# A change to a kernel

A Trainium2 kernel in Tile. Each change is traced through the code before it is run; then its result is given, and at the end why.

## The inputs

From the reference program:

~~~python
D_MODEL = 2048
BATCH = 1
SEQ = 512
DEPTH = 1
CONV_WIDTH = D_MODEL // 2
CONV_K = 3
HEAD_DIM = 128
ATTN_WIDTH = D_MODEL // 2
N_HEADS = ATTN_WIDTH // HEAD_DIM
D_FF = 4 * D_MODEL
BLOCK_Q = 128
EPS = 1e-6
SPLIT_SIZES = (CONV_WIDTH, CONV_WIDTH, CONV_WIDTH,
               ATTN_WIDTH, ATTN_WIDTH, ATTN_WIDTH,
               N_HEADS, D_MODEL, D_MODEL)
IN_COLS = sum(SPLIT_SIZES)
SPLIT_POINTS = tuple(int(v) for v in np.cumsum(SPLIT_SIZES)[:-1])
kernel_name = "hybrid_conv_fox_gated_block"
_drawn_inputs = setup_inputs
def setup_inputs(seed: int = 0) -> dict:
    key = jax.random.key(seed)
    ks = jax.random.split(key, 14)
    nrm = jax.random.normal
    x = nrm(ks[0], (BATCH, SEQ, D_MODEL), jnp.float32)
    g_mix = 1.0 + 0.02 * nrm(ks[1], (DEPTH, D_MODEL), jnp.float32)
    w_in = nrm(ks[2], (DEPTH, D_MODEL, IN_COLS), jnp.float32) * D_MODEL ** -0.5
    b_f = 2.0 + 0.5 * nrm(ks[3], (DEPTH, N_HEADS), jnp.float32)
    b_gate = 0.02 * nrm(ks[4], (DEPTH, 2 * D_MODEL), jnp.float32)
    conv_w = nrm(ks[5], (DEPTH, CONV_K, CONV_WIDTH), jnp.float32) * CONV_K ** -0.5
    w_conv_out = nrm(ks[6], (DEPTH, CONV_WIDTH, D_MODEL), jnp.float32) * CONV_WIDTH ** -0.5
    w_attn_out = nrm(ks[7], (DEPTH, ATTN_WIDTH, D_MODEL), jnp.float32) * ATTN_WIDTH ** -0.5
    w_mix_out = nrm(ks[8], (DEPTH, D_MODEL, D_MODEL), jnp.float32) * D_MODEL ** -0.5
    g_mlp = 1.0 + 0.02 * nrm(ks[9], (DEPTH, D_MODEL), jnp.float32)
    w_ff1 = nrm(ks[10], (DEPTH, D_MODEL, D_FF), jnp.float32) * D_MODEL ** -0.5
    w_ff2 = nrm(ks[11], (DEPTH, D_FF, D_MODEL), jnp.float32) * D_FF ** -0.5
    g_final = 1.0 + 0.02 * nrm(ks[12], (D_MODEL,), jnp.float32)
    return {"x": x, "g_mix": g_mix, "w_in": w_in, "b_f": b_f, "b_gate": b_gate,
            "conv_w": conv_w, "w_conv_out": w_conv_out, "w_attn_out": w_attn_out,
            "w_mix_out": w_mix_out, "g_mlp": g_mlp, "w_ff1": w_ff1, "w_ff2": w_ff2,
            "g_final": g_final}
def setup_inputs(seed=0):
    import zlib
    import numpy as np
    out = dict(_drawn_inputs(seed))
    spreads = {}
    factors = {'g_mix': 2.867, 'b_gate': 8.0, 'g_mlp': 11.716, 'g_final': 8.474}
    for name, (base, spread) in spreads.items():
        noise = np.random.default_rng([zlib.crc32(name.encode()), seed]).standard_normal(out[name].shape)
        drawn = base * np.exp(spread * noise) if base else spread * noise
        out[name] = __import__('jax').numpy.asarray(drawn.astype(out[name].dtype))
    for name, factor in factors.items():
        out[name] = (out[name] * factor).astype(out[name].dtype)
    return out
~~~

## The kernel

This version passes the check below.

~~~python
from contextlib import ExitStack
import concourse.bass as bass
import concourse.tile as tile
from concourse import mybir
from concourse._compat import with_exitstack
from concourse.masks import make_identity
F32 = mybir.dt.float32
F32R = mybir.dt.float32r
BF16 = mybir.dt.bfloat16
AF = mybir.ActivationFunctionType
ALU = mybir.AluOpType
AX = mybir.AxisListType
P = 128
S = 512
D = 2048
KT = D // P
NT = S // P
HS = S // 2
CW = D // 2
CT = CW // P
AW = D // 2
NH = AW // P
DFF = 4 * D
EPS = 1e-6
NEG = -1.0e30
COL_K, COL_Q = 3 * CW + AW, 3 * CW
COL_AV = 3 * CW + 2 * AW
COL_F = COL_AV + AW
COL_GC = COL_F + NH
COL_GA = COL_GC + D
VW = AW // 4
V1W = (AW // 2 + NH) // 2
QSCALE = float(P) ** -0.5
WBUF, SHIFT, PAD = 33 * 64, 16, 16
ORDER = ("A11", "A12", "S4", "S2", "S3", "S1", "A22")
PLACE = {"A11": 0, "A12": 1, "S4": 2, "S2": 3, "S1": 4, "S3": 5, "A22": 6}
@with_exitstack
def tile_hybrid_block(ctx: ExitStack, tc, x, g_mix, w_in, b_f, b_gate, conv_w, w_conv_out,
                      w_attn_out, w_mix_out, g_mlp, w_ff1, w_ff2, g_final, out):
    nc = tc.nc
    x, out = x[0], out[0]
    w_in, w_conv_out, w_attn_out, w_mix_out = w_in[0], w_conv_out[0], w_attn_out[0], w_mix_out[0]
    w_ff1, w_ff2 = w_ff1[0], w_ff2[0]
    const = ctx.enter_context(tc.tile_pool(name="const", bufs=1))
    stat = ctx.enter_context(tc.tile_pool(name="stat", bufs=2))
    main = ctx.enter_context(tc.tile_pool(name="main", bufs=1))
    pp = ExitStack()
    psum = pp.enter_context(tc.tile_pool(name="psum", bufs=1, space=bass.MemoryType.PSUM, reuse_waits="tile"))
    dram = ctx.enter_context(tc.tile_pool(name="dram", bufs=1, space=bass.MemoryType.DRAM))
    def phase(name):
        return tc.tile_pool(name=name, bufs=1, reuse_waits="tile")
    def bank(i, name):
        return psum.tile([P, S], F32, tag=f"p{i}", name=name)
    def pair(i, dt, name):
        return main.tile([P, 2, D], dt, tag=f"t{i}", name=name)
    def otile(shape, name, dt=F32):
        return main.tile(shape, dt, tag="o", name=name, bufs=5)
    v_d = dram.tile([NT, P, AW], F32, name="v_d")
    kq_d = dram.tile([2, NH, P, S], F32, name="kq_d")
    z_d = dram.tile([3, CT, P, S], F32, name="z_d")
    g_d = dram.tile([2, KT, P, S], F32, name="g_d")
    y_d = dram.tile([CT, P, S], F32, name="y_d")
    a_d = dram.tile([CT, P, S], F32, name="a_d")
    x1_d = dram.tile([NT, P, D], F32, name="x1_d")
    c_d = [dram.tile([P, 2, HS], F32, name=f"c_d{i}") for i in range(DFF // S)]
    s_d = [dram.tile([P, 7, 2, 4, HS], F32, name=f"s_d{i}") for i in range(DFF // 1024)]
    warm = const.tile([P, 1], F32, name="warm")
    nc.vector.memset(warm, 0.0)
    nc.scalar.activation(out=warm, in_=warm, func=AF.Square)
    ident = const.tile([P, P], F32, name="ident")
    make_identity(nc, ident)
    mhalf = const.tile([P, 1], F32, name="mhalf")
    nc.gpsimd.memset(mhalf, -0.5)
    NV = 4 * KT + 3 * CT
    cols = const.tile([P, NV], F32, name="cols")
    bf = const.tile([P, NH], F32, name="bf")
    fl = const.tile([P, NT, NH], F32, name="fl")
    gmixT, gmlpT = cols[:, 0:KT], cols[:, KT:2 * KT]
    bgT = cols[:, 2 * KT:4 * KT]
    cwT = cols[:, 4 * KT:]
    def split(src, hi, lo):
        nc.scalar.activation(out=hi, in_=src, func=AF.Copy)
        nc.vector.tensor_tensor(out=lo, in0=src, in1=hi.bitcast(F32), op=ALU.subtract)
    def sub(out, a, b):
        nc.vector.tensor_tensor(out=out, in0=a, in1=b, op=ALU.subtract)
    def add(out, a, b):
        nc.vector.tensor_tensor(out=out, in0=a, in1=b, op=ALU.add)
    def parts(shape, at=0):
        q, w = shape[1:]
        return tuple(main.tile([P, WBUF], F32R, tag=tag, name=tag, bufs=2)[:, at:at + q * w]
                     .rearrange("p (q c) -> p q c", q=q) for tag in ("th", "tl"))
    otile([P, 2, V1W], "lay")
    for i in range(4):
        main.tile([P, KT // 2, V1W], F32, tag=f"x{i}", name="lay")
    main.tile([P, PAD], F32, tag="pad", name="lay")
    parts([P, 4, S])
    for i in range(7):
        pair(i, F32, "lay")
    def mm_cols(ps, Sx, hi, lo, first):
        ps = ps[0].rearrange("p (j s) -> p j s", j=2)
        nq = hi.shape[1]
        for part in range(2):
            for q in range(nq):
                Sh, Sl = Sx(q)
                for j in range(2):
                    o, js = ps[:, j, :], slice(j * P, (j + 1) * P)
                    if part == 0:
                        nc.tensor.matmul(o, hi[:, q, js], Sh, start=first and q == 0 and j == 0, stop=False,
                                         skip_group_check=True)
                        nc.tensor.matmul(o, hi[:, q, js], Sl, start=False, stop=False, skip_group_check=True)
                    else:
                        nc.tensor.matmul(o, lo[:, q, js], Sh, start=False, stop=q == nq - 1, skip_group_check=True)
    def mm_rows(ps, Sx, hi, lo, first):
        nq, w = hi.shape[1], hi.shape[2]
        for b in range(2):
            o = ps[b][:, :w] if len(ps) == 2 else ps[0][:, b * w:(b + 1) * w]
            begin = first and (b == 0 or len(ps) == 2)
            ts = slice(b * P, (b + 1) * P)
            for part in range(2):
                for q in range(nq):
                    Sh, Sl = (e[:, ts] for e in Sx(q))
                    if part == 0:
                        nc.tensor.matmul(o, Sh, hi[:, q, :], start=begin and q == 0, stop=False, skip_group_check=True)
                        nc.tensor.matmul(o, Sl, hi[:, q, :], start=False, stop=False, skip_group_check=True)
                    else:
                        nc.tensor.matmul(o, Sh, lo[:, q, :], start=False, stop=q == nq - 1, skip_group_check=True)
    def moving(t):
        return lambda q: (t[:, 0, q, :], t[:, 1, q, :])
    free, later = [0, 1, 2, 3], []
    class Group:
        def __init__(self, view, c1, c2, w, ST, mm, banks, put, scale=1.0):
            self.view, self.cs, self.w, self.ST, self.mm, self.banks = view, (c1, c2), w, ST, mm, banks
            self.put, self.scale, self.at = put, scale, {}
        def load(self, i, j):
            t = main.tile([P, KT // 2, self.w], F32, tag=f"x{free[0]}", name=f"x{i}{j}")
            self.at[i, j] = free.pop(0)
            c = self.cs[j]
            src = self.view[:, c:c + self.w].rearrange("(q two p) c -> two p q c", two=2, p=P)
            nc.sync.dma_start(out=t, in_=src[i])
            return t
        def acc(self, which):
            return [bank(i, which) for i in self.banks["abcd".index(which)]]
        def run(self, ps, n, src, first):
            hi, lo = parts([P, KT // 2, self.w], SHIFT if self.w == HS else 0)
            split(src, hi, lo)
            self.mm(ps, self.ST(n), hi, lo, first)
        def snap(self, ps, scale=1.0):
            s = otile([P, 2, self.w], "o")
            if len(ps) == 1:
                nc.scalar.activation(out=s, in_=ps[0][:, :2 * self.w].rearrange("p (b c) -> p b c", b=2), func=AF.Copy,
                                     scale=scale)
            else:
                for b in range(2):
                    nc.scalar.activation(out=s[:, b, :], in_=ps[b][:, :self.w], func=AF.Copy, scale=scale)
            return s
        def plus(self, s, ps, scale=1.0):
            if len(ps) == 1:
                pairs = [(s, ps[0][:, :2 * self.w].rearrange("p (b c) -> p b c", b=2))]
            else:
                pairs = [(s[:, b, :], ps[b][:, :self.w]) for b in range(2)]
            for o, p in pairs:
                if scale == 1.0:
                    add(o, p, o)
                else:
                    nc.vector.scalar_tensor_tensor(out=o, in0=p, scalar=scale, in1=o, op0=ALU.mult, op1=ALU.add)
        def done(self, *ij):
            free.append(self.at.pop(ij))
        def head(self, keep=False):
            X = self.X = {}
            X[0, 0], X[1, 0] = self.load(0, 0), self.load(1, 0)
            self.a = self.acc("a")
            self.run(self.a, "A11", X[0, 0], True)
            s1 = self.snap(self.a)
            b = self.acc("b")
            self.run(b, "A12", X[1, 0], True)
            self.plus(s1, b)
            if not keep:
                self.done(0, 0)
                self.done(1, 0)
            self.put(0, 0, s1)
        def tail(self):
            if self.at:
                X = self.X
            else:
                X = {(i, 0): self.load(i, 0) for i in range(2)}
            X[0, 1], X[1, 1] = self.load(0, 1), self.load(1, 1)
            a = self.a
            c = self.acc("c")
            self.run(c, "S4", X[1, 1], True)
            while later:
                later.pop(0)()
            sub(X[0, 0], X[0, 1], X[0, 0])
            sub(X[0, 1], X[1, 1], X[0, 1])
            sub(X[1, 1], X[1, 1], X[0, 0])
            self.run(a, "S2", X[1, 1], False)
            sub(X[1, 0], X[1, 0], X[1, 1])
            self.done(1, 1)
            s2 = self.snap(a)
            d = self.acc("d")
            self.run(d, "S3", X[0, 1], True)
            self.done(0, 1)
            d1 = self.snap(d, self.scale)
            self.run(a, "S1", X[0, 0], False)
            self.done(0, 0)
            s4 = self.snap(a, self.scale)
            add(d1, d1, s4)
            self.put(1, 1, d1)
            self.plus(s4, c, self.scale)
            self.put(0, 1, s4)
            self.run(d, "A22", X[1, 0], False)
            self.done(1, 0)
            self.plus(s2, d)
            self.put(1, 0, s2)
    def eights(t, w=S):
        return tuple(t[:, e].rearrange("p (k s) -> p k s", s=w) for e in range(2))
    def wchunk(view, k0, c0, slot):
        raw = main.tile([P, 4, S], F32, tag=f"x{slot}", name="raw")
        nc.sync.dma_start(out=raw, in_=view[k0 * P:(k0 + 4) * P, c0:c0 + S].rearrange("(q p) c -> p q c", p=P))
        hi, lo = parts([P, 4, S])
        split(raw, hi, lo)
        return hi, lo
    turns = [0]
    def slot(slots):
        turns[0] += 1
        return slots[turns[0] % len(slots)]
    def gemm_t(view, kt, c0, act, banks, consume, slots=(0, 3, 2)):
        ps = [bank(i, "pt") for i in banks]
        for k0 in range(0, kt, 4):
            hi, lo = wchunk(view, k0, c0, slot(slots))
            for j in range(4):
                js = slice(j * P, (j + 1) * P)
                for q in range(4):
                    k = k0 + q
                    xh, xl = act(k)
                    nc.tensor.matmul(ps[j], hi[:, q, js], xh, start=k == 0, stop=False)
                    nc.tensor.matmul(ps[j], hi[:, q, js], xl, start=False, stop=False)
                    nc.tensor.matmul(ps[j], lo[:, q, js], xh, start=False, stop=k == kt - 1)
        for j in range(4):
            consume(j, ps[j])
    def mm3(ps, xh, xl, hi, lo, first, last):
        nc.tensor.matmul(ps, xh, hi, start=first, stop=False)
        nc.tensor.matmul(ps, xh, lo, start=False, stop=False)
        nc.tensor.matmul(ps, xl, hi, start=False, stop=last)
    def gemm_n(view, kt, c0, act, banks, consume, toks=range(NT), slots=(0, 3, 2), between={}):
        ps = {t: bank(i, "pn") for t, i in zip(toks, banks)}
        for k0 in range(0, kt, 4):
            hi, lo = wchunk(view, k0, c0, slot(slots))
            for t in toks:
                for q in range(4):
                    xh, xl = act(k0 + q, t)
                    mm3(ps[t], xh, xl, hi[:, q, :], lo[:, q, :], k0 + q == 0, k0 + q == kt - 1)
            between.get(k0 // 4, lambda: None)()
        for t in toks:
            consume(t, ps[t])
    def rstd_of(part):
        v = stat.tile([P, 1], F32, tag="v", name="v")
        nc.vector.tensor_reduce(out=v, in_=part, axis=AX.X, op=ALU.add)
        r = stat.tile([P, 1], F32, tag="r", name="r")
        nc.gpsimd.tensor_tensor(out=r, in0=v, in1=mhalf, op=ALU.pow)
        return r
    def square_part(src, part, junk):
        nc.scalar.activation(out=junk, in_=src, func=AF.Square, scale=D ** -0.5, accum_out=part)
    class Quarters:
        def __init__(self, ph, gT):
            self.gT = gT
            self.ST = {}
            for n in ("A11", "A12"):
                self.tiles(n)
            self.h1 = self.quad(pair(PLACE["S1"], F32, "h1"))
            self.h2 = self.quad(ph.tile([P, 2, D], F32, tag="h", name="h2"))
            self.H = {(0, 0): self.h1[:, 1], (1, 0): self.h1[:, 0], (0, 1): self.h2[:, 1], (1, 1): self.h2[:, 0]}
        def moving(self, n):
            return moving(self.ST[n])
        def quad(self, t):
            return t.rearrange("p e (q s) -> p e q s", q=KT // 2)
        def tiles(self, n):
            self.ST[n] = self.quad(pair(PLACE[n], F32R, n))
        def put(self, n, src, ts=slice(0, HS)):
            split(src[:, :, ts], self.ST[n][:, 0, :, ts], self.ST[n][:, 1, :, ts])
        def block(self, xt, part, t):
            r = rstd_of(part)
            i, ts = t // 2, slice(t % 2 * P, (t % 2 + 1) * P)
            dg = const.tile([P, P], F32, tag="dg", name="dg", bufs=2)
            nc.vector.tensor_scalar(out=dg, in0=ident, scalar1=r, scalar2=None, op0=ALU.mult)
            for c in range(4):
                pt = bank(6 + c % 2, "ptr")
                for k in range(4):
                    nc.tensor.matmul(pt[:, k * P:(k + 1) * P], xt[:, (4 * c + k) * P:(4 * c + k + 1) * P], dg,
                                     start=True, stop=True)
                p2 = pt.rearrange("p (q two b) -> p two q b", two=2, b=P)
                g2 = self.gT[:, 4 * c:4 * c + 4].rearrange("p (q two) -> p two q", two=2)
                for par in range(2):
                    nc.vector.tensor_tensor(out=self.H[i, par][:, 2 * c:2 * c + 2, ts], in0=p2[:, par],
                                            in1=g2[:, par].unsqueeze(2).to_broadcast([P, 2, P]), op=ALU.mult)
            if i == 0:
                self.put("A11", self.H[0, 0], ts)
                self.put("A12", self.H[0, 1], ts)
            else:
                self.put("A22", self.H[1, 1], ts)
        def sums(self):
            H = self.H
            add(H[1, 1], H[1, 0], H[1, 1])
            sub(H[1, 0], H[0, 0], H[1, 0])
            sub(H[0, 0], H[1, 1], H[0, 0])
            sub(H[0, 1], H[0, 1], H[0, 0])
            for n, h in (("S4", (0, 1)), ("S2", (0, 0)), ("S3", (1, 0)), ("S1", (1, 1))):
                self.tiles(n)
                self.put(n, H[h])
    ph = ExitStack()
    px = ph.enter_context(phase("px"))
    xin = []
    xp = [pair(2 + i, F32, "xn") for i in range(2)]
    for t in range(NT):
        h = xp[t // 2][:, t % 2]
        n = 4 if t == 0 else 2
        for i in range(n):
            nc.sync.dma_start(out=h[:, i * D // n:(i + 1) * D // n], in_=x[t * P:(t + 1) * P, i * D // n:(i + 1) * D // n])
        xin.append(h)
        if t == 0:
            rows = main.tile([NV, P], F32, tag="x3", name="rows")
            r0 = 0
            for src, n in ((g_mix[0], KT), (g_mlp[0], KT), (b_gate[0], 2 * KT)):
                nc.scalar.dma_start(out=rows[r0:r0 + n, :], in_=src.rearrange("(k p) -> k p", p=P))
                r0 += n
            nc.scalar.dma_start(out=rows[r0:r0 + 3 * CT, :], in_=conv_w[0].rearrange("j (k p) -> (j k) p", p=P))
            nc.scalar.dma_start(out=bf, in_=b_f.to_broadcast([P, NH]))
            pv = bank(7, "pv")
            nc.tensor.transpose(pv[:, :NV], rows, ident[:NV, :NV])
            nc.vector.tensor_copy(cols, pv[:, :NV])
    ss1 = const.tile([P, NT, 5], F32, name="ss1")
    nc.vector.memset(ss1[:, :, 4:5], EPS)
    Q1 = Quarters(px, gmixT)
    junk = pair(6, F32, "junk")[:, 1]
    def squares(t):
        for i in range(4):
            square_part(xin[t][:, i * S:(i + 1) * S], ss1[:, t, i:i + 1], junk[:, i * S:(i + 1) * S])
    for t in (0, 1):
        squares(t)
        Q1.block(xin[t], ss1[:, t, :], t)
    for t in (2, 3):
        squares(t)
    Q1.tiles("A22")
    for t in (2, 3):
        Q1.block(xin[t], ss1[:, t, :], t)
    def store_v(c0, w):
        def put(i, j, v):
            c = c0 + j * w
            n = min(w, AW - c)
            nc.sync.dma_start(out=v_d[2 * i:2 * i + 2, :, c:c + n].rearrange("t p c -> p t c"), in_=v[:, :, :n])
            if n < w:
                add(fl[:, 2 * i:2 * i + 2, :], v[:, :, n:], bf.unsqueeze(1).to_broadcast([P, 2, NH]))
        return put
    def store_kq(hp):
        def put(i, j, v):
            nc.sync.dma_start(out=kq_d[j, 2 * hp:2 * hp + 2, :, i * HS:(i + 1) * HS].rearrange("b p c -> p b c"), in_=v)
        return put
    cV = COL_AV + AW // 2
    gV1 = Group(w_in, cV, cV + V1W, V1W, Q1.moving, mm_rows, ((0, 1), (2, 3), (6, 7), (4, 5)), store_v(AW // 2, V1W))
    gV0 = Group(w_in, COL_AV, COL_AV + VW, VW, Q1.moving, mm_rows, ((4,), (3,), (6,), (7,)), store_v(0, VW))
    def kq(hp, banks):
        return Group(w_in, COL_K + hp * HS, COL_Q + hp * HS, HS, Q1.moving, mm_cols, banks, store_kq(hp), QSCALE)
    def steady(n):
        return ((2 + n % 2,), (3 - n % 2,), (0,), (1,))
    def whole(g):
        g.head(True)
        g.tail()
    heads = [gV0] + [kq(hp, ((a,), (3,), (6,), (7,))) for hp, a in enumerate((0, 1, 2, 5))]
    for g in heads:
        g.head()
    Q1.sums()
    ph.close()
    for g in heads:
        g.tail()
    whole(gV1)
    ph = ExitStack()
    pb = ph.enter_context(phase("pb"))
    def at(name, shape=None, dt=F32):
        return pb.tile(shape or [P, S], dt, tag="at", name=name, bufs=6)
    fa = const.tile([P, NT, NH], F32, name="fa")
    nc.scalar.activation(out=fa, in_=fl, func=AF.Abs)
    nc.scalar.activation(out=fa, in_=fa, func=AF.Exp, scale=-1.0)
    nc.scalar.activation(out=fa, in_=fa, func=AF.Ln, bias=1.0)
    lf = const.tile([P, NT, NH], F32, name="lf")
    nc.vector.tensor_scalar(out=lf, in0=fl, scalar1=0.0, scalar2=None, op0=ALU.min)
    nc.vector.tensor_tensor(out=lf, in0=lf, in1=fa, op=ALU.subtract)
    ut = at("ut")
    nc.gpsimd.memset(ut, 1.0)
    nc.gpsimd.affine_select(out=ut[:, :P], in_=ut[:, :P], compare_op=ALU.is_ge, fill=0.0, base=0,
                            pattern=[[1, P]], channel_multiplier=-1)
    pc = bank(4, "pc")
    for t in range(NT):
        nc.tensor.matmul(pc[:NH, t * P:], lf[:, t, :], ut[:, :S - t * P], start=(t == 0), stop=(t == NT - 1))
    ncT = at("ncT", [NH, S])
    nc.vector.tensor_scalar(out=ncT, in0=pc[:NH, :], scalar1=-1.0, scalar2=None, op0=ALU.mult)
    pcn = bank(5, "pcn")
    for t in range(NT):
        nc.tensor.transpose(pcn[:, t * NH:(t + 1) * NH], ncT[:, t * P:(t + 1) * P], ident[:NH, :NH])
    cn = const.tile([P, NT, NH], F32, name="cn")
    nc.vector.tensor_scalar(out=cn.rearrange("p t h -> p (t h)"), in0=pcn[:, :NT * NH], scalar1=-1.0, scalar2=None,
                            op0=ALU.mult)
    identb = const.tile([P, P], BF16, name="identb")
    nc.vector.tensor_copy(identb, ident)
    maskb = const.tile([P, P], BF16, name="maskb")
    nc.gpsimd.memset(maskb, 0.0)
    nc.gpsimd.affine_select(out=maskb, in_=maskb, compare_op=ALU.is_ge, fill=NEG, base=0,
                            pattern=[[-1, P]], channel_multiplier=1)
    cparts = pb.tile([96, S], BF16, name="cparts")
    nc.gpsimd.memset(cparts, 0.0)
    c1 = at("c1", [NH, S])
    nc.vector.tensor_copy(cparts[0:NH, :], ncT)
    nc.vector.tensor_tensor(out=c1, in0=ncT, in1=cparts[0:NH, :], op=ALU.subtract)
    nc.vector.tensor_copy(cparts[32:32 + NH, :], c1)
    c1b = at("c1b", [NH, S], BF16)
    nc.vector.tensor_copy(c1b, c1)
    c2 = at("c2", [NH, S])
    nc.vector.tensor_tensor(out=c2, in0=c1, in1=c1b, op=ALU.subtract)
    nc.vector.tensor_copy(cparts[64:64 + NH, :], c2)
    sel = pb.tile([96, NH, P], BF16, name="sel")
    nc.gpsimd.memset(sel, 0.0)
    for b in range(3):
        nc.vector.tensor_copy(sel[32 * b:32 * b + NH, :, :],
                              identb[0:NH, 0:NH].unsqueeze(2).to_broadcast([NH, NH, P]))
    mt = [0]
    def m1(name):
        mt[0] += 1
        return bank(4 + mt[0] % 4, name)
    def attend(h):
        kT, qT = at("kT"), at("qT")
        nc.sync.dma_start(out=kT, in_=kq_d[0, h])
        nc.sync.dma_start(out=qT, in_=kq_d[1, h])
        vv = at("vv", [P, NT, P])
        nc.sync.dma_start(out=vv, in_=v_d[:, :, h * P:(h + 1) * P].rearrange("t p c -> p t c"))
        o = bank(4, "o")
        for qi in range(NT):
            n = (qi + 1) * P
            qs = slice(qi * P, n)
            sc = bank(5 + 2 * (qi % 2), "sc")
            nc.tensor.matmul(sc[:, :n], qT[:, qs], kT[:, :n], start=True, stop=False)
            nc.tensor.matmul(sc[:, :n], sel[:, h, :], cparts[:, :n], start=False, stop=False)
            nc.tensor.matmul(sc[:, qs], identb, maskb, start=False, stop=True)
            nm = stat.tile([P, 1], F32, tag="nm", name="nm")
            nc.vector.tensor_reduce(out=nm, in_=sc[:, :n], axis=AX.X, op=ALU.max, negate=True)
            bias = stat.tile([P, 1], F32, tag="bias", name="bias")
            nc.vector.scalar_tensor_tensor(out=bias, in0=nm, scalar=cn[:, qi, h:h + 1], in1=cn[:, qi, h:h + 1],
                                           op0=ALU.subtract, op1=ALU.add)
            p = at("p")
            sm = stat.tile([P, 1], F32, tag="sm", name="sm")
            nc.scalar.activation(out=p[:, :n], in_=sc[:, :n], func=AF.Exp, bias=bias, accum_out=sm)
            rs = stat.tile([P, 1], F32, tag="rs", name="rs")
            nc.vector.reciprocal(out=rs, in_=sm)
            nc.vector.tensor_scalar(out=p[:, :n], in0=p[:, :n], scalar1=rs, scalar2=None, op0=ALU.mult)
            tp = bank(6, "tp")
            for ki in range(qi + 1):
                nc.tensor.transpose(tp[:, ki * P:(ki + 1) * P], p[:, ki * P:(ki + 1) * P], ident)
            pt = at("pt")
            nc.vector.tensor_copy(pt[:, :n], tp[:, :n])
            for ki in range(qi + 1):
                nc.tensor.matmul(o[:, qs], vv[:, ki, :], pt[:, ki * P:(ki + 1) * P], start=(ki == 0), stop=(ki == qi))
        ov = at("ov")
        nc.scalar.activation(out=ov, in_=o, func=AF.Copy)
        nc.sync.dma_start(out=a_d[h], in_=ov)
    def conv_job(f):
        cv, cc, cb = at("cv"), at("cc"), at("cb")
        for k, t in enumerate((cb, cc, cv)):
            nc.sync.dma_start(out=t, in_=z_d[k, f])
        u = at("u", [P, S + 2])
        nc.gpsimd.memset(u[:, 0:2], 0.0)
        nc.vector.tensor_tensor(out=u[:, 2:], in0=cv, in1=cc, op=ALU.mult)
        w = [cwT[:, i * CT + f:i * CT + f + 1] for i in range(3)]
        y = at("y")
        nc.vector.tensor_scalar(out=y, in0=u[:, 0:S], scalar1=w[0], scalar2=None, op0=ALU.mult)
        for i in (1, 2):
            nc.vector.scalar_tensor_tensor(out=y, in0=u[:, i:S + i], scalar=w[i], in1=y, op0=ALU.mult, op1=ALU.add)
        nc.vector.tensor_tensor(out=y, in0=cb, in1=y, op=ALU.mult)
        nc.sync.dma_start(out=y_d[f], in_=y)
    n = 0
    for g in (4, 2, 0, 5, 3, 1):
        def put_z(i, j, v, g=g):
            f = 4 * (g % 2) + 2 * j
            nc.sync.dma_start(out=z_d[g // 2, f:f + 2, :, i * HS:(i + 1) * HS].rearrange("b p c -> p b c"), in_=v)
        if n < NH // 2:
            for h in (2 * n, 2 * n + 1):
                attend(h)
        whole(Group(w_in, g * S, g * S + HS, HS, Q1.moving, mm_cols, steady(n), put_z))
        n += 1
    for f in range(CT):
        conv_job(f)
    for f in range(0, KT, 2):
        def put_g(i, j, v, f=f):
            for b in range(2):
                k = j * KT + f + b
                nc.scalar.activation(out=v[:, b, :], in_=v[:, b, :], func=AF.Sigmoid, bias=bgT[:, k:k + 1])
            nc.sync.dma_start(out=g_d[j, f:f + 2, :, i * HS:(i + 1) * HS].rearrange("b p c -> p b c"), in_=v)
        whole(Group(w_in, COL_GC + f * P, COL_GA + f * P, HS, Q1.moving, mm_cols, steady(n), put_g))
        n += 1
    def split_from(src, tags):
        r = []
        for i in range(2):
            hi, lo = eights(pair(tags[i], F32R, "act"))
            for k in range(4):
                raw = at("raw")
                nc.sync.dma_start(out=raw, in_=src[4 * i + k])
                split(raw, hi[:, k, :], lo[:, k, :])
            r.append((hi, lo))
        return lambda k: tuple(e[:, k % 4, :] for e in r[k // 4])
    yact = split_from(y_d, (0, 1))
    aact = split_from(a_d, (2, 3))
    ph.close()
    ph = ExitStack()
    pc_ = ph.enter_context(phase("pc"))
    M = {}
    M[0, 0], M[0, 1], M[1, 0] = (eights(pair(i, F32R, "m"), HS) for i in (4, 5, 6))
    M[1, 1] = eights(pc_.tile([P, 2, D], F32R, tag="h", name="m"), HS)
    for c in range(4):
        held = main.tile([P, 4, S], F32, tag="x1", name="held")
        def gate(k, j, c=c):
            t = otile([P, S], "gt")
            nc.sync.dma_start(out=t, in_=g_d[k, 4 * c + j])
            return t
        def cons_cv(j, ps, held=held, gate=gate):
            g = gate(0, j)
            nc.vector.tensor_tensor(out=held[:, j, :], in0=ps, in1=g, op=ALU.mult)
        def cons_at(j, ps, held=held, gate=gate, c=c):
            g = gate(1, j)
            nc.vector.tensor_tensor(out=g, in0=ps, in1=g, op=ALU.mult)
            add(g, g, held[:, j, :])
            k = 4 * c + j
            for p in range(2):
                hi, lo = M[p, k // 8]
                split(g[:, p * HS:(p + 1) * HS], hi[:, k % 8, :], lo[:, k % 8, :])
        gemm_t(w_conv_out, CT, c * S, yact, range(4), cons_cv)
        gemm_t(w_attn_out, CT, c * S, aact, range(4, 8), cons_at)
    ss2 = const.tile([P, NT, 5], F32, name="ss2")
    nc.vector.memset(ss2[:, :, 4:5], EPS)
    def rows_block(*at):
        t = main.tile([P, 2, 2, S], F32, tag="x1", name="x1")
        for e, (i, c) in enumerate(at):
            nc.gpsimd.dma_start(out=t[:, e], in_=x[i * HS:(i + 1) * HS, c * S:(c + 1) * S].rearrange(
                "(t p) c -> p t c", p=P))
            X1[i, c] = t[:, e]
    def mact(k, t):
        hi, lo = M[t // 2, k // 8]
        ts = slice(t % 2 * P, (t % 2 + 1) * P)
        return hi[:, k % 8, ts], lo[:, k % 8, ts]
    def add_into(c):
        def f(t, ps):
            xs = X1[t // 2, c][:, t % 2, :]
            add(xs, ps, xs)
            square_part(xs, ss2[:, t, c:c + 1], ps)
            if t % 2:
                i = t // 2
                nc.gpsimd.dma_start(out=x1_d[2 * i:2 * i + 2, :, c * S:(c + 1) * S].rearrange("t p c -> p t c"),
                                    in_=X1[i, c])
        return f
    class Blocks:
        def __init__(self):
            self.T, self.at, self.F = {}, {}, {}
            for c in (0, 1):
                self.piece(2 * c, [(n, c) for n in ("A11", "A12", "A22", "S1")])
                self.piece(2 * c + 1, [("S2", c), ("S4", c), ("S3", c), ("A22", c + 2)])
        def piece(self, k, names):
            t = main.tile([P, 4, 2, 2, HS], F32R, tag=f"t{k}", name="ST")
            self.T[k] = t
            for e, name in enumerate(names):
                self.at[name] = (k, e)
        def moving(self, n):
            def f(q):
                k, e = self.at[n, q // 2]
                return self.T[k][:, e, 0, q % 2, :], self.T[k][:, e, 1, q % 2, :]
            return f
        def put(self, name, c, src):
            k, e = self.at[name, c]
            split(src, self.T[k][:, e, 0], self.T[k][:, e, 1])
        def turn(self, i, c, banks=(6, 7)):
            self.F[i, c] = [bank(b, "ptr").rearrange("p (two s) -> p two s", two=2) for b in banks]
            for q, pt in enumerate(self.F[i, c]):
                for par in range(2):
                    k = 2 * q + par
                    for t in range(2):
                        nc.tensor.transpose(pt[:, par, t * P:(t + 1) * P], X1[i, c][:, t, k * P:(k + 1) * P], ident)
        def gained(self, i, c):
            up, down = otile([P, 2, HS], "up"), otile([P, 2, HS], "down")
            for q, pt in enumerate(self.F[i, c]):
                for par, o in enumerate((up, down)):
                    k = 4 * c + 2 * q + par
                    nc.scalar.activation(out=o[:, q, :], in_=pt[:, par, :], func=AF.Copy, scale=gmlpT[:, k:k + 1])
            self.F[i, c] = up, down
        def split_banks(self, c):
            for par, name in enumerate(("A11", "A12")):
                k, e = self.at[name, c]
                for q, pt in enumerate(self.F[0, c]):
                    hi, lo = (self.T[k][:, e, h, q, :] for h in range(2))
                    g = gmlpT[:, 4 * c + 2 * q + par:4 * c + 2 * q + par + 1]
                    nc.scalar.activation(out=hi, in_=pt[:, par, :], func=AF.Copy, scale=g)
                    nc.vector.scalar_tensor_tensor(out=lo, in0=pt[:, par, :], scalar=g, in1=hi.bitcast(F32), op0=ALU.mult,
                                                   op1=ALU.subtract)
        def split_first(self, c):
            self.put("A11", c, self.F[0, c][0])
            self.put("A12", c, self.F[0, c][1])
        def sums(self, c):
            (a11, a12), (a21, a22) = self.F[0, c], self.F[1, c]
            self.put("A22", c, a22)
            add(a22, a21, a22)
            self.put("S1", c, a22)
            sub(a21, a11, a21)
            self.put("S3", c, a21)
            sub(a11, a22, a11)
            self.put("S2", c, a11)
            sub(a12, a12, a11)
            self.put("S4", c, a12)
    X1 = {}
    rows_block((0, 0), (1, 0))
    gemm_n(w_mix_out, KT, 0, mact, range(4), add_into(0))
    rows_block((0, 1), (1, 1))
    Q2 = Blocks()
    def first(c):
        Q2.turn(0, c)
        Q2.gained(0, c)
        Q2.split_first(c)
    def second(c):
        Q2.turn(1, c)
        Q2.gained(1, c)
    gemm_n(w_mix_out, KT, S, mact, (4, 5, 0, 1), add_into(1), between={0: lambda: first(0), 1: lambda: second(0),
                                                                       2: lambda: Q2.sums(0)})
    rows_block((0, 2), (0, 3))
    gemm_n(w_mix_out, KT, 2 * S, mact, (2, 3), add_into(2), (0, 1),
           between={0: lambda: first(1), 1: lambda: second(1), 2: lambda: Q2.sums(1)})
    def first2():
        Q2.turn(0, 2)
        Q2.gained(0, 2)
    gemm_n(w_mix_out, KT, 3 * S, mact, (4, 5), add_into(3), (0, 1), between={0: first2})
    Q2.piece(4, [("A11", 2), ("A12", 2), ("A11", 3), ("A12", 3)])
    Q2.piece(5, [(n, 2) for n in ("S2", "S4", "S3", "S1")])
    def first3():
        Q2.turn(0, 3, (4, 5))
        rows_block((1, 2), (1, 3))
    gemm_n(w_mix_out, KT, 2 * S, mact, (0, 1), add_into(2), (2, 3),
           between={0: first3, 1: lambda: Q2.split_first(2), 2: lambda: Q2.split_banks(3)})
    def sums2():
        Q2.sums(2)
        Q2.gained(0, 3)
    gemm_n(w_mix_out, KT, 3 * S, mact, (2, 3), add_into(3), (2, 3), between={0: lambda: second(2), 1: sums2})
    Q2.piece(6, [(n, 3) for n in ("S2", "S4", "S3", "S1")])
    second(3)
    def factors():
        ms, r = (const.tile([P, NT], F32, name=n) for n in ("ms", "r4"))
        nc.vector.tensor_reduce(out=ms, in_=ss2, axis=AX.X, op=ALU.add)
        nc.gpsimd.tensor_tensor(out=r, in0=ms, in1=mhalf.to_broadcast([P, NT]), op=ALU.pow)
        ones = const.tile([P, P], F32, tag="dg", name="ones", bufs=2)
        nc.vector.memset(ones, 1.0 / S)
        pt = bank(6, "mean")
        nc.tensor.matmul(pt[:, :NT], ones, ms, start=True, stop=True)
        mean, common, back = (const.tile([P, 1], F32, name=n) for n in ("mean", "common", "back"))
        nc.vector.tensor_reduce(out=mean, in_=pt[:, :NT], axis=AX.X, op=ALU.add)
        nc.gpsimd.tensor_tensor(out=common, in0=mean, in1=mhalf, op=ALU.pow)
        nc.vector.reciprocal(out=back, in_=common)
        nc.vector.tensor_scalar(out=r, in0=r, scalar1=back, scalar2=None, op0=ALU.mult)
        nc.vector.tensor_tensor(out=r, in0=r, in1=r, op=ALU.mult)
        return common, r
    def put_u(g):
        quarters = {}
        def square(v, out):
            nc.scalar.activation(out=out, in_=v, func=AF.Square)
        def sums(j):
            r = pf.tile([P, 7, HS], F32, tag="r", name="r")
            if j == 0:
                nc.gpsimd.dma_start(out=r[:, 0:6:5], in_=c_d[g])
            else:
                square(quarters[0, j], r[:, 0:6:5])
            low = quarters[1, j]
            square(low[:, 1, :], r[:, 3, :])
            square(low[:, 0, :], low[:, 0, :])
            add(r[:, 4, :], low[:, 0, :], r[:, 3, :])
            sub(r[:, 1, :], r[:, 0, :], low[:, 0, :])
            sub(r[:, 2, :], r[:, 4, :], r[:, 0, :])
            sub(r[:, 6, :], r[:, 5, :], r[:, 2, :])
            h = pf.tile([P, 7, HS], F32R, tag="rh", name="rh")
            nc.scalar.activation(out=h, in_=r, func=AF.Copy)
            nc.vector.tensor_tensor(out=r, in0=r, in1=h.bitcast(F32), op=ALU.subtract)
            q = 2 * (g % 2) + j
            nc.gpsimd.dma_start(out=s_d[g // 2][:, :, 0, q, :], in_=h.bitcast(F32))
            nc.gpsimd.dma_start(out=s_d[g // 2][:, :, 1, q, :], in_=r)
        def put(i, j, v):
            nc.scalar.activation(out=v, in_=v, func=AF.Relu, scale=common)
            if (i, j) == (0, 0):
                square(v, v)
                nc.gpsimd.dma_start(out=c_d[g], in_=v)
                return
            quarters[i, j] = v
            if j == 0:
                later.append(lambda: sums(0))
            elif len(quarters) == 2:
                sums(1)
        return put
    def ff1(g, banks):
        return Group(w_ff1, g * S, g * S + HS, HS, Q2.moving, mm_cols, banks, put_u(g))
    ph.close()
    ph = ExitStack()
    pf = ph.enter_context(phase("pf"))
    n = turns[0] + 1
    free[:] = [(0, 3, 2)[(n + i) % 3] for i in range(3)] + [1]
    heads = [ff1(g, ((4 + g,), (0,), (1,), (7,))) for g in range(2)]
    common, turned = factors()
    heads[0].head(True)
    Q2.sums(3)
    heads[1].head()
    for g in heads:
        g.tail()
    US = ((4, ("A11", "S3")), (5, ("S2", "A22")), (6, ("S1", "A12")), (2, ("S4",)))
    def load_sums(seg, ks, ST):
        for k in ks:
            place, names = US[k]
            t = main.tile([P, 2, 2, 4, HS], F32R, tag=f"t{place}", name="us")
            nc.gpsimd.dma_start(out=t[:, :len(names)].bitcast(F32), in_=s_d[seg][:, 2 * k:2 * k + len(names)])
            for e, n in enumerate(names):
                ST[n] = moving(t[:, e])
    for g in range(2, DFF // S):
        group = ff1(g, ((2 + 2 * (g % 2),), (3,), (1,), (7,)))
        group.head(True)
        if g == DFF // S - 1:
            us0 = {}
            load_sums(0, (0,), us0)
        group.tail()
    load_sums(0, (1, 2, 3), us0)
    later.pop()()
    ph.close()
    pp.close()
    ph = ExitStack()
    pg = ph.enter_context(phase("pg"))
    pairs = ph.enter_context(tc.tile_pool(name="pairs", bufs=1, space=bass.MemoryType.PSUM, reuse_waits="tile"))
    xp = [pair(i, F32, "x1") for i in (0, 1)]
    x1 = [xp[t // 2][:, t % 2] for t in range(NT)]
    ss3 = const.tile([P, NT, 5], F32, name="ss3")
    nc.vector.memset(ss3[:, :, 4:5], EPS)
    NSEG, NW = DFF // 1024, 1024
    def finish(i, j, cg, ps):
        c = 2 * cg + j
        for e in range(2):
            t = 2 * i + e
            xs = x1[t][:, c * S:(c + 1) * S]
            nc.vector.scalar_tensor_tensor(out=xs, in0=ps[:, e], scalar=turned[:, t:t + 1], in1=xs, op0=ALU.mult, op1=ALU.add)
            square_part(xs, ss3[:, t, c:c + 1], otile([P, S], "junk"))
            if (i, c) != (0, 3):
                nc.vector.tensor_tensor(out=xs, in0=xs, in1=gf[:, c * S:(c + 1) * S], op=ALU.mult)
    def residual(i, j, cg):
        c = 2 * cg + j
        old = pg.tile([P, 2, S], F32, tag="old", name="old", bufs=2)
        nc.gpsimd.dma_start(out=old, in_=x1_d[2 * i:2 * i + 2, :, c * S:(c + 1) * S].rearrange("t p c -> p t c"))
        for e in range(2):
            t = 2 * i + e
            xs = x1[t][:, c * S:(c + 1) * S]
            nc.vector.scalar_tensor_tensor(out=xs, in0=xs, scalar=turned[:, t:t + 1], in1=old[:, e], op0=ALU.mult,
                                           op1=ALU.add)
    def banks2(i, name):
        return pairs.tile([P, 2, S], F32, tag=f"q{i}", name=name)
    def unit(seg, cg, ST):
        a, d = banks2(cg, "a"), banks2(1 - cg, "d")
        if seg == 0:
            kept[cg] = banks2(2 + cg, "b")
        b = kept[cg]
        X, at = {}, {}
        for i, j in ((0, 0), (0, 1), (1, 1), (1, 0)):
            at[i, j] = free.pop(0)
            t = main.tile([P, 4, S], F32, tag=f"x{at[i, j]}", name=f"y{i}{j}")
            c = NW * cg + S * j
            src = w_ff2[seg * 1024:(seg + 1) * 1024, c:c + S].rearrange("(q two p) c -> two p q c", two=2, p=P)
            nc.sync.dma_start(out=t, in_=src[i])
            X[i, j] = t
        def run(ps, n, src, first):
            hi, lo = parts([P, 4, S])
            split(src, hi, lo)
            mm_rows((ps[:, 0], ps[:, 1]), ST[n], hi, lo, first)
        last = seg == NSEG - 1
        begun = set()
        def into(i, j, ps, end=False):
            c = NW * cg + S * j
            xs = xp[i][:, :, c:c + S]
            if last and end:
                finish(i, j, cg, ps)
            elif seg == 0 and (i, j) not in begun:
                nc.scalar.activation(out=xs, in_=ps, func=AF.Copy)
            else:
                add(xs, ps, xs)
            begun.add((i, j))
        run(a, "A11", X[0, 0], True)
        sub(X[0, 0], X[0, 1], X[0, 0])
        sub(X[0, 1], X[1, 1], X[0, 1])
        into(0, 0, a)
        run(d, "S3", X[0, 1], True)
        free.append(at[0, 1])
        t2 = main.tile([P, 4, S], F32, tag="t3", name="t2")
        sub(t2, X[1, 1], X[0, 0])
        into(1, 1, d)
        run(a, "S2", t2, False)
        sub(t2, X[1, 0], t2)
        into(1, 0, a)
        if last:
            residual(1, 0, cg)
        run(d, "A22", t2, False)
        into(1, 0, d, True)
        if last:
            residual(1, 1, cg)
        run(a, "S1", X[0, 0], False)
        free.append(at[0, 0])
        into(1, 1, a, True)
        if last:
            residual(0, 0, cg)
        run(b, "A12", X[1, 0], seg == 0)
        free.append(at[1, 0])
        if last:
            into(0, 0, b, True)
            residual(0, 1, cg)
        run(a, "S4", X[1, 1], False)
        free.append(at[1, 1])
        into(0, 1, a, True)
    kept = {}
    for seg in range(NSEG):
        ST = us0
        if seg > 0:
            ST = {}
            load_sums(seg, range(4), ST)
        if seg == 1:
            gf = pg.tile([P, D], F32, tag="h", name="gf")
            nc.gpsimd.dma_start(out=gf, in_=g_final.partition_broadcast(P))
        for cg in range(2):
            unit(seg, cg, ST)
    for t in (2, 3, 0, 1):
        r = rstd_of(ss3[:, t, :])
        rows_t = slice(t * P, (t + 1) * P)
        xt = x1[t]
        nc.scalar.activation(out=xt[:, 0:S], in_=xt[:, 0:S], func=AF.Copy, scale=r)
        nc.sync.dma_start(out=out[rows_t, 0:S], in_=xt[:, 0:S])
        if t < 2:
            nc.vector.scalar_tensor_tensor(out=xt[:, 3 * S:], in0=xt[:, 3 * S:], scalar=r, in1=gf[:, 3 * S:],
                                           op0=ALU.mult, op1=ALU.mult)
        else:
            nc.vector.tensor_scalar(out=xt[:, 3 * S:], in0=xt[:, 3 * S:], scalar1=r, scalar2=None, op0=ALU.mult)
        nc.scalar.activation(out=xt[:, S:2 * S], in_=xt[:, S:2 * S], func=AF.Copy, scale=r)
        nc.scalar.dma_start(out=out[rows_t, S:2 * S], in_=xt[:, S:2 * S])
        nc.vector.tensor_scalar(out=xt[:, 2 * S:3 * S], in0=xt[:, 2 * S:3 * S], scalar1=r, scalar2=None, op0=ALU.mult)
        nc.sync.dma_start(out=out[rows_t, 2 * S:], in_=xt[:, 2 * S:])
    ph.close()
_INS = ['x', 'g_mix', 'w_in', 'b_f', 'b_gate', 'conv_w', 'w_conv_out', 'w_attn_out', 'w_mix_out', 'g_mlp',
        'w_ff1', 'w_ff2', 'g_final']
_OUTS = [((1, 512, 2048), 'float32')]
def kernel(**inputs):
    import numpy as _np
    import concourse.bacc as _bacc
    import concourse.tile as _tile
    from concourse import mybir as _mybir
    from concourse.bass_utils import run_bass_kernel_spmd as _run
    nc = _bacc.Bacc("TRN2", target_bir_lowering=False, num_devices=1)
    arrays, args = {}, []
    for name in _INS:
        a = _np.ascontiguousarray(inputs[name])
        arrays[f"in_{name}_dram"] = a
        args.append(nc.dram_tensor(f"in_{name}_dram", a.shape, _mybir.dt.from_np(a.dtype), kind="ExternalInput").ap())
    for i, (shape, dtype) in enumerate(_OUTS):
        dt = _mybir.dt.from_np(_np.dtype(dtype))
        args.append(nc.dram_tensor(f"out_{i}_dram", shape, dt, kind="ExternalOutput").ap())
    with _tile.TileContext(nc) as tc:
        tile_hybrid_block(tc, *args)
    r = _run(nc, [arrays], core_ids=[0])
    got = tuple(r.results[0][f"out_{i}_dram"] for i in range(len(_OUTS)))
    return got[0]
~~~

## The check

Each version is built for the chip and then run in the instruction-level simulator with its race detector on. The run must end, and the outputs must be finite and agree with the reference within bounds. A version can fail by a data race, a semaphore race, a deadlock, NaN or inf, wrong values, a read of memory that it has not written, or a refusal by the build. The simulator fills memory that was never written with NaN and refuses most reads of bytes that still belong to an earlier tile. Tile gives a tile its slot at its first write; tiles of one tag take their slots in the order in which the code first writes them, while other ready work may be reordered; a deadlock over slots is found when the kernel is built. The race detector takes semaphore waits and drains, with what follows from them, as order. Queue order serves between TensorE's matmuls and transposes, except in the row-tile case below; on another engine it does not order a compute instruction's write after an earlier compute instruction's read, whatever the distance. It also counts as data races, when nothing orders them, two engines on one PSUM bank and 32-partition quadrant, reads included; two matmuls from different row tiles of one tiling mode into one bank and quadrant; and two Pool instructions in which different Q7 cores both read or both write the same 16 partitions, the cores being counted from each operand's start partition. A wait on an engine's compute instruction covers its earlier compute instructions. Most reads of SBUF or PSUM bytes last written under another tensor's name are refused, padding included.

## Change 1, to the kernel above

~~~diff
--- before.py
+++ after.py
@@ -165,12 +165,13 @@
                     nc.vector.scalar_tensor_tensor(out=o, in0=p, scalar=scale, in1=o, op0=ALU.mult, op1=ALU.add)
         def done(self, *ij):
             free.append(self.at.pop(ij))
-        def head(self, keep=False):
+        def head(self, keep=False, between=lambda: None):
             X = self.X = {}
             X[0, 0], X[1, 0] = self.load(0, 0), self.load(1, 0)
             self.a = self.acc("a")
             self.run(self.a, "A11", X[0, 0], True)
             s1 = self.snap(self.a)
+            between()
             b = self.acc("b")
             self.run(b, "A12", X[1, 0], True)
             self.plus(s1, b)
@@ -641,22 +642,20 @@
         Q2.gained(0, 3)
     gemm_n(w_mix_out, KT, 3 * S, mact, (2, 3), add_into(3), (2, 3), between={0: lambda: second(2), 1: sums2})
     Q2.piece(6, [(n, 3) for n in ("S2", "S4", "S3", "S1")])
-    second(3)
-    def factors():
-        ms, r = (const.tile([P, NT], F32, name=n) for n in ("ms", "r4"))
+    def factors(common, r):
+        ms = const.tile([P, NT], F32, name="ms")
         nc.vector.tensor_reduce(out=ms, in_=ss2, axis=AX.X, op=ALU.add)
         nc.gpsimd.tensor_tensor(out=r, in0=ms, in1=mhalf.to_broadcast([P, NT]), op=ALU.pow)
         ones = const.tile([P, P], F32, tag="dg", name="ones", bufs=2)
         nc.vector.memset(ones, 1.0 / S)
         pt = bank(6, "mean")
         nc.tensor.matmul(pt[:, :NT], ones, ms, start=True, stop=True)
-        mean, common, back = (const.tile([P, 1], F32, name=n) for n in ("mean", "common", "back"))
+        mean, back = (const.tile([P, 1], F32, name=n) for n in ("mean", "back"))
         nc.vector.tensor_reduce(out=mean, in_=pt[:, :NT], axis=AX.X, op=ALU.add)
         nc.gpsimd.tensor_tensor(out=common, in0=mean, in1=mhalf, op=ALU.pow)
         nc.vector.reciprocal(out=back, in_=common)
         nc.vector.tensor_scalar(out=r, in0=r, scalar1=back, scalar2=None, op0=ALU.mult)
         nc.vector.tensor_tensor(out=r, in0=r, in1=r, op=ALU.mult)
-        return common, r
     def put_u(g):
         quarters = {}
         def square(v, out):
@@ -700,8 +699,11 @@
     n = turns[0] + 1
     free[:] = [(0, 3, 2)[(n + i) % 3] for i in range(3)] + [1]
     heads = [ff1(g, ((4 + g,), (0,), (1,), (7,))) for g in range(2)]
-    common, turned = factors()
-    heads[0].head(True)
+    common, turned = const.tile([P, 1], F32, name="common"), const.tile([P, NT], F32, name="turned")
+    def rest():
+        second(3)
+        factors(common, turned)
+    heads[0].head(True, rest)
     Q2.sums(3)
     heads[1].head()
     for g in heads:
~~~

### Trace

1. Hunks in order.
 - `head` gains `between=lambda: None`, called after `s1 = self.snap(self.a)` and before `b = self.acc("b")`.
 - The standalone `second(3)` after `Q2.piece(6, ...)` goes. It used PSUM tags p6 and p7, two "o" tiles, and the slot of tag x1.
 - `factors` now takes `common` and `r` as arguments, allocates only ms, ones, mean and back in pool `const`, and returns nothing.
 - `common` [P,1] and `turned` [P,NT] are allocated beside the heads. `rest()` runs `second(3)` and then `factors(common, turned)`, and is passed as `heads[0].head(True, rest)`.

2. Other callers of `head`: `g.head()` and `g.head(True)` keep the default, which does nothing. Only `heads[0]` of the ff1 phase gets `rest`. Both positions match the signature `(keep, between)`.

3. Does anything read `common` or `turned` before they are written? Outside `factors`, the readers are `put` in `put_u` (`scale=common`), `finish` and `residual`. `heads = [ff1(...)]` only builds closures. The names are bound before `heads[0].head`. Inside `head`, the order is snap, `between()`, the b matmuls, `self.plus(s1, b)`, `self.put(0, 0, s1)`. `common` is therefore written by `nc.gpsimd.tensor_tensor(out=common, in0=mean, ...)` in program order before the first Relu, and `turned` by the first pow and two VectorE instructions. The write and the reads use the same tile objects, so the tensor names agree and the dependency is tracked.

4. Operands and space in `factors`. The instructions are unchanged: the Pool ops touch only SBUF (ms, mhalf, mean), and VectorE reads the PSUM mean as its one PSUM input. `turned` replaces `r4` with the same shape [P,4], and `common` is the same [P,1]. The const pool holds the same bytes. Names in that pool stay distinct: ms, mean, back, common, turned. All of the Pool operands start at partition 0, so each core works on its own sixteen rows.

5. Does A11 of `heads[0]` need anything that `second(3)` writes? `Q2.moving("A11")` with q = 0..7 reads blocks c = 0..3. Blocks 0 and 1 come from `split_first` in `first(0)` and `first(1)`, block 2 from `Q2.split_first(2)`, and block 3 from `Q2.split_banks(3)`, all emitted in the earlier `between` dictionaries. A12 has the same sources. `second(3)` produces F[1,3], which only `Q2.sums(3)` consumes, and that line still follows `heads[0].head(True, rest)`. S1, S2, S3, S4 and A22 are first read in the tails, after `sums(3)`.

6. Slots of "o", bufs=5. `sums2` runs `Q2.sums(2)`, the last reader of F[0,2] and F[1,2], and then `gained(0, 3)` makes two tiles that stay live. Old order: F[1,3] up and down, then s1, giving 5. New order: s1, then up and down, also 2+1+2 = 5. Could the two new tiles be stuck behind s1, whose release waits for `put`, which waits for `common`? They would be if only four slots were available. The fourth and fifth slots last held tiles whose readers end in `sums(2)`, so up and down are granted without s1's release. The next tile, s1 of `heads[1]`, needs one slot back: the emitted `sums(3)` reads all four F tiles before it, and `put(0,0)` of `heads[0]` ends with its c_d store. No cycle exists.

7. PSUM banks, each with its previous user.
 - p4 (a of `heads[0]`): formerly F[0,3][0], last read by `gained(0, 3)` in `sums2`, which is earlier.
 - p6 and p7 (turn(1,3)): formerly turn(1,2), read by `gained(1, 2)` in `second(2)`, which is earlier.
 - p6 again ("mean"): after `gained(1, 3)` copies both banks out; `second(3)` precedes `factors` in `rest`.
 - p0 (b): formerly the gemm_n sums of tokens 2 and 3 for c=2, consumed by `add_into(2)`.
 - p7 as d is first written in the tail.

 While `rest` runs, a in p4 has already been snapped but its accumulation continues later in `tail` with `start=False`. Do the transposes or the mean matmul clear its bits? The Trainium skill's PSUM page says that a first matmul clears only the bank it writes, on the quadrants it writes. These writes go to p6 and p7, so p4 keeps its sums. b goes to p0.

8. Slot x1. X1[1,2] and X1[1,3] live in tag x1, and `turn(1, 3)` reads X1[1,3]. `free` is a rotation of 0, 3, 2 followed by 1. `heads[0].load` pops the first two; with `keep=True` they are not returned. `heads[1]` then takes the third and x1. Its x1 write is emitted after the transposes of `rest`, so the order of first writes is satisfied and X1 is not overwritten before it is read. The x1_d stores were emitted in `add_into`, earlier still. `turns[0]` is unaffected by `second`, so the rotation is unchanged.

9. Queue waits. Moving `second(3)` behind A11 puts its transposes after A11's matmuls in the code. A11 waits for the two splits of load (0,0), whose slot was last held by a wchunk already consumed. That load does not depend on the transposes or on `factors`. On ScalarE, snap waits for A11, and gained waits for the transposes emitted after it. `mean` waits for `ms`, which waits for the squares of the last gemm. The chain points forward only.

10. Pools. `ph.close()` and `phase("pf")` now come before `second(3)`. That function touches main, psum and gmlpT in const, none of which was closed. pc_ holds only M[1,1], read by the gemms already emitted. `Q2.piece(6)` takes t6 at its first write in `sums(3)`, after M[1,0]'s last reader in both versions.

11. Values. `ss2` has all four columns per token plus EPS before `factors`. The products and sums have the same operands as before; only their placement changed. `ones` takes a dg slot whose earlier users ended in `Q1.block`.

12. Weighing: no fault was found. The riskiest new access is the "o" tag with s1 ahead of F[1,3] in five slots. It closes because `Q2.sums(2)` precedes `gained(0, 3)` and leaves exactly three slots. The late binding of `common` closes on `between()` standing ahead of `self.put(0, 0, s1)`. The forecast is that the check is passed.

Verdict before the run: it passes the check (chance of passing: 94 in 100).

### Result

The version passed the check. It also gave the right result on a Trainium2 chip.

## Why change 1 passed

A near version deadlocked:

~~~text
DeadlockException: Deadlock detected!
Tile factors_11631 (needed by I-11718, InstTensorTensor from kernel.py::655) is waiting for a slot of tag 'factors' (without tag= or offset=, a tile's tag is its name) of pool 'const' (bufs=1); all of that tag's slots are held by factors_11632.
Tile o_12334 (needed by I-12335, InstActivation from kernel.py::150) is waiting for a slot of tag 'o' (without tag= or offset=, a tile's tag is its name) of pool 'main' (bufs=5); all of that tag's slots are held by o_11690, o_11836, o_12022, o_12077, o_12131.
[cut]
~~~

From that version to this one:

~~~diff
--- before.py
+++ after.py
@@ -700,10 +700,11 @@
     free[:] = [(0, 3, 2)[(n + i) % 3] for i in range(3)] + [1]
     heads = [ff1(g, ((4 + g,), (0,), (1,), (7,))) for g in range(2)]
-    common, turned = (const.tile([P, n], F32, name="factors") for n in (1, NT))
+    common, turned = const.tile([P, 1], F32, name="common"), const.tile([P, NT], F32, name="turned")
     def rest():
         second(3)
         factors(common, turned)
     heads[0].head(True, rest)
-    heads[1].head(False, lambda: Q2.sums(3))
+    Q2.sums(3)
+    heads[1].head()
     for g in heads:
         g.tail()
~~~

The riskiest lines are the new allocation of `common` and `turned` in pool `const`, which has bufs=1. In the near version both tiles have `name="factors"`, and a tile's tag is its name, so two tiles share one slot. A slot goes to the first write. `factors` writes `r` (turned) by the first pow, before `common`, so `turned` takes the slot and keeps it until its readers in `residual` and `finish`. The pow into `common` can never get it. The message says this: `factors_11631`, needed by an `InstTensorTensor`, waits for `factors_11632`.

The "o" line of the message is likely the consequence. `put` scales its Relu by `common`, so the first `s1` is never released, and later snaps fill the other four slots. None of the held tiles is named `up` or `down`.

Here the names are "common" and "turned", so each has its own slot. The rule is in the message and in Tile's slot allocation. The near version also ran `Q2.sums(3)` inside the second head; that difference alone was not run.

The other tight place, tag "o", also holds: `Q2.sums(2)` is the last reader of the four tiles of F[0,2] and F[1,2] and stands before `gained(0, 3)`, which takes two of five slots, leaving three for `s1` and F[1,3]. The chip run is also right.

The trace in hindsight. Step 4 decided it: "Names in that pool stay distinct: ms, mean, back, common, turned." Step 6 closed the "o" tag with the right count: 5 slots, less two for F[0,3], leaves three for `s1`, `up` and `down`.

One false step. Step 7 says "p0 (b): formerly the gemm_n sums of tokens 2 and 3 for c=2"; with banks `(0, 1)` and tokens `(2, 3)`, p0 held token 2 only and p1 held token 3. The conclusion stands, since `add_into(2)` consumes both before the head.

The result settles the doubts about slots, late binding of `common`, and moving `second(3)` behind A11. No step rested on a left-out line.

To carry over. When a change allocates several long-lived tiles from a bufs=1 pool, check that their names or tags differ, and if they share one, whether the tile written first can be released before the next is written.
